# Modulated mixer block: RWKV, LRU and SGU branches, then gated FFN

A Trainium2 kernel in Tile, and a series of changes to it. Each change is traced through the code, then its result is given.

`trunk` handles the sequence as two halves of 512 columns: a mixing loop writes the RWKV, LRU and SGU outputs to the DRAM tile `yd`, and later loops run the output projection, the gated FFN and the final norm. Large products go through `gemm`, where weights and activations are each split into an F32R `hi` and a remainder `lo`, and three matmuls per k accumulate in a PSUM tile. SyncE issues the DMAs, TensorE does the matmuls and most transposes, VectorE, ScalarE and GpSimd share the elementwise work, VectorE runs the scans, and VectorE and ScalarE read PSUM. Activation pairs live in tag "h" (18 slots), tag "h2" (16 slots) and, for the FFN products, tag "ac" (24 slots), and weights stream through "wraw" (3), "wlo" (2) and "whi" (2). Tile derives the semaphores from the tile accesses, and a tile's slot passes on only after every access to it.

## The inputs

The reference program's inputs, by name, type and shape:

~~~text
x: float32 [1, 1024, 1024]
c: float32 [1, 1024]
w_mod: float32 [1, 1024, 6144]
b_mod: float32 [1, 6144]
norm_mix: float32 [1, 1024]
w_in: float32 [1, 1024, 2688]
w_out: float32 [1, 1024, 1024]
sgu_ln_g: float32 [1, 256]
sgu_ln_b: float32 [1, 256]
sgu_w: float32 [1, 4, 128, 128]
sgu_b: float32 [1, 4, 128]
lru_conv_w: float32 [1, 4, 384]
lru_conv_b: float32 [1, 384]
lru_w_a: float32 [1, 6, 64, 64]
lru_b_a: float32 [1, 384]
lru_w_x: float32 [1, 6, 64, 64]
lru_b_x: float32 [1, 384]
lru_lambda: float32 [1, 384]
rwkv_mu: float32 [1, 1408]
rwkv_w0: float32 [1, 384]
rwkv_w2: float32 [1, 64, 384]
rwkv_a0: float32 [1, 384]
rwkv_a2: float32 [1, 64, 384]
rwkv_g2: float32 [1, 128, 384]
rwkv_k_k: float32 [1, 384]
rwkv_k_a: float32 [1, 384]
rwkv_r_k: float32 [1, 6, 64]
rwkv_ln_w: float32 [1, 384]
rwkv_ln_b: float32 [1, 384]
norm_ffn: float32 [1, 1024]
ffn_w_up: float32 [1, 1024, 5632]
ffn_conv_w: float32 [1, 3, 2816]
ffn_conv_b: float32 [1, 2816]
ffn_w_down: float32 [1, 2816, 1024]
norm_final: float32 [1024]
~~~

## The kernel

This version passes the check below.

~~~python
import math
from contextlib import ExitStack
import numpy as np
import concourse.bass as bass
import concourse.tile as tile
from concourse import mybir
from concourse._compat import with_exitstack
F32 = mybir.dt.float32
F32R = mybir.dt.float32r
I32 = mybir.dt.int32
AF = mybir.ActivationFunctionType
ALU = mybir.AluOpType
PSUM = bass.MemoryType.PSUM
DRAM = bass.MemoryType.DRAM
P = 128
D = 1024
S = 1024
H = 512
KT = D // P
D_FF = 2816
FT = D_FF // P
EPS = 1e-6
LN_EPS = 1e-5
GN_EPS = 64e-5
LRU_C = 8.0
KAP = math.exp(-0.5)
_PCOLS = [
    ("c", 8), ("b_mod", 48), ("norm_mix", 8), ("norm_ffn", 8), ("norm_final", 8),
    ("lru_conv_w", 12), ("lru_conv_b", 3), ("lru_b_a", 3), ("lru_b_x", 3), ("lru_lambda", 3),
    ("rwkv_mu", 11), ("rwkv_w0", 3), ("rwkv_a0", 3), ("rwkv_k_k", 3), ("rwkv_k_a", 3),
    ("rwkv_r_k", 3), ("rwkv_ln_w", 3), ("rwkv_ln_b", 3),
    ("ffn_conv_w", 66), ("ffn_conv_b", 22),
]
_POFF = {}
_o = 0
for _n, _w in _PCOLS:
    _POFF[_n] = _o
    _o += _w
NPAR = _o
C_ID, C_M64, C_M128, C_BONE, C_HSEL, C_HM, C_SCAN, C_EYE = 0, 128, 256, 384, 512, 514, 515, 1027
NCONST = 1027 + 128
FBLK = [(0, 5), (5, 10), (10, 14), (14, 18), (18, 22)]
NT2, NTB, NF2 = 10, 9, 7
NWR, NWL, NH = 3, 2, 18
WENG = None
@with_exitstack
def trunk(ctx: ExitStack, tc: tile.TileContext, xT, wmod, w_in, w_v, w_out, w_up, w_down,
          par, const, sgu_ln, sgu_wT, sgu_b, lora, g2w, lruw, outT):
    nc = tc.nc
    V, A, G, T, SY = nc.vector, nc.scalar, nc.gpsimd, nc.tensor, nc.sync
    cp = ctx.enter_context(tc.tile_pool(name="cp", bufs=1))
    wp = ctx.enter_context(tc.tile_pool(name="wp", bufs=2))
    hp = ctx.enter_context(tc.tile_pool(name="hp", bufs=NH))
    drp = ctx.enter_context(tc.tile_pool(name="dr", bufs=1, space=DRAM))
    pr = cp.tile([P, NPAR], F32, name="pr")
    SY.dma_start(pr, par)
    cst = cp.tile([P, NCONST], F32, name="cst")
    SY.dma_start(cst, const)
    def col(name, i=0, n=1):
        return pr[:, _POFF[name] + i: _POFF[name] + i + n]
    ident = cst[:, C_ID:C_ID + P]
    m64 = cst[:, C_M64:C_M64 + P]
    m128 = cst[:, C_M128:C_M128 + P]
    bone = cst[:, C_BONE:C_BONE + P]
    hsel = cst[:, C_HSEL:C_HSEL + 2]
    hm16 = cst[:, C_HM:C_HM + 1]
    scanm = cst[:, C_SCAN:C_SCAN + H]
    ey = cst[:, C_EYE:C_EYE + P]
    ones = cp.tile([P, 1], F32, name="ones")
    G.memset(ones, 1.0)
    modc = cp.tile([P, 48], F32, name="modc")
    sg1 = cp.tile([P, 8], F32, name="sg1")
    sg2 = cp.tile([P, 8], F32, name="sg2")
    cs = cp.tile([P, 8], F32, name="cs")
    A.activation(cs, col("c", 0, 8), AF.Tanh, scale=0.5)
    V.tensor_scalar(cs, cs, 0.5, 0.5, ALU.mult, ALU.add)
    V.tensor_tensor(cs, cs, col("c", 0, 8), ALU.mult)
    omu = cp.tile([P, 11], F32, name="omu")
    V.tensor_scalar(omu, col("rwkv_mu", 0, 11), -1.0, 1.0, ALU.mult, ALU.add)
    hw0 = cp.tile([P, 3], F32, name="hw0")
    V.tensor_scalar(hw0, col("rwkv_w0", 0, 3), 0.5, None, ALU.mult)
    ha0 = cp.tile([P, 3], F32, name="ha0")
    V.tensor_scalar(ha0, col("rwkv_a0", 0, 3), 0.5, None, ALU.mult)
    hbx = cp.tile([P, 3], F32, name="hbx")
    V.tensor_scalar(hbx, col("lru_b_x", 0, 3), 0.5, None, ALU.mult)
    hka = cp.tile([P, 3], F32, name="hka")
    V.tensor_scalar(hka, col("rwkv_k_a", 0, 3), 0.5, None, ALU.mult)
    oka = cp.tile([P, 3], F32, name="oka")
    V.tensor_scalar(oka, hka, -1.0, 1.0, ALU.mult, ALU.add)
    cryC = cp.tile([P, 11], F32, name="cryC")
    cryB = cp.tile([P, 9], F32, name="cryB")
    hlast = cp.tile([P, 3], F32, name="hlast")
    SS = cp.tile([P, 3, 64], F32, name="SS")
    sp4 = cp.tile([P, 3], F32, name="sp4")
    sp8 = cp.tile([P, 3], F32, name="sp8")
    spt = cp.tile([P, 12], F32, name="spt")
    e_, s_, s2_, a_ = spt[:, 0:3], spt[:, 3:6], spt[:, 6:9], spt[:, 9:12]
    lam = col("lru_lambda", 0, 3)
    A.activation(e_, lam, AF.Abs)
    A.activation(e_, e_, AF.Exp, scale=-1.0)
    G.tensor_scalar(s_, e_, 2.0, None, ALU.add)
    V.reciprocal(s_, s_)
    G.tensor_tensor(s_, s_, e_, ALU.mult)
    G.tensor_tensor(s2_, s_, s_, ALU.mult)
    G.memset(a_, 1.0 / 19)
    for n in range(17, 0, -2):
        G.tensor_tensor(a_, a_, s2_, ALU.mult)
        G.tensor_scalar(a_, a_, 1.0 / n, None, ALU.add)
    G.tensor_tensor(a_, a_, s_, ALU.mult)
    G.tensor_scalar(s_, lam, -1.0, 0.0, ALU.mult, ALU.max)
    V.scalar_tensor_tensor(s_, a_, 2.0, s_, ALU.mult, ALU.add)
    G.tensor_scalar(sp8, s_, -LRU_C, None, ALU.mult)
    G.tensor_scalar(sp4, s_, 0.5 * LRU_C, None, ALU.mult)
    def rsqrt(v, n, nm):
        t = cp.tile([P, 3, 16], F32, tag="rsq", name=f"rsq_{nm}", bufs=3)
        y, h, u = t[:, 0, 0:n], t[:, 1, 0:n], t[:, 2, 0:n]
        yi = y.bitcast(I32)
        V.tensor_single_scalar(yi, v.bitcast(I32), 1, ALU.arith_shift_right)
        V.tensor_scalar(yi, yi, -1.0, float(0x5F3759DF), ALU.mult, ALU.add)
        V.tensor_scalar(h, v, -0.5, None, ALU.mult)
        for _ in range(3):
            V.tensor_tensor(u, y, y, ALU.mult)
            V.tensor_tensor(u, u, h, ALU.mult)
            V.scalar_tensor_tensor(y, u, 1.5, y, ALU.add, ALU.mult)
        return y
    def split(src, hi, lo, eng=None):
        A.copy(hi, src)
        (eng or V).tensor_tensor(lo, src, hi.bitcast(F32), ALU.subtract)
    def load_w(src, nm, eng=None):
        k, c = src.shape[-2:]
        n = k * c
        raw = wp.tile([P, 1024], F32, tag="wraw", name=f"wr_{nm}", bufs=NWR)
        lo = wp.tile([P, 1024], F32R, tag="wlo", name=f"wl_{nm}", bufs=NWL)
        hi = wp.tile([P, 1024], F32R, tag="whi", name=f"wh_{nm}", bufs=NWL)
        SY.dma_start(raw[:, :n], src.rearrange("p k c -> p (k c)"))
        split(raw[:, :n], hi[:, :n], lo[:, :n], eng)
        return (hi[:, :n].rearrange("p (k c) -> p k c", c=c),
                lo[:, :n].rearrange("p (k c) -> p k c", c=c))
    def gemm(ps, w, acts):
        hi, lo = w
        for k, (ah, al) in enumerate(acts):
            T.matmul(ps, hi[:, k, :], ah, start=(k == 0), stop=False)
            T.matmul(ps, hi[:, k, :], al, start=False, stop=False)
            T.matmul(ps, lo[:, k, :], ah, start=False, stop=(k == len(acts) - 1))
    def sumsq_bcast(acc, psp, pool, tag, nm, bufs):
        pss = psp.tile([P, H], F32, tag="m", name=f"pss_{nm}")
        for j in range(4):
            T.matmul(pss[:, j:j + 1], acc[:, j * P:(j + 1) * P], ones, start=True, stop=True)
        return rstd_bcast(pss, psp, pool, tag, nm, bufs)
    def rstd_bcast(pss, psp, pool, tag, nm, bufs):
        v = cp.tile([P, 4], F32, tag="rsv", name=f"rsv_{nm}", bufs=2)
        V.tensor_scalar(v, pss[:, 0:4], 1.0 / D, EPS, ALU.mult, ALU.add)
        r = rsqrt(v, 4, nm)
        rb = pool.tile([P, H], F32, tag=tag, name=f"rb_{nm}", bufs=bufs)
        pb = psp.tile([P, H], F32, tag="m", name=f"pb_{nm}")
        for j in range(4):
            T.matmul(pb[:, j * P:(j + 1) * P], r[:, j:j + 1].broadcast_to([P, P]), ident, start=True, stop=True)
        A.copy(rb, pb)
        return rb
    def htile(nm):
        return tuple(hp.tile([P, H], F32R, tag="h", name=f"{nm}{p}") for p in "hl")
    def mod_block(m, pool, wtile, bufs, psp, ap=False):
        acc = pool.tile([P, H], F32, tag="macc", name=f"macc{m}", bufs=bufs)
        for k2 in range(KT // 2):
            wt = wtile(f"wm{m}_{k2}")
            SY.dma_start(wt, wmod[m, k2])
            for j in range(2):
                k = 2 * k2 + j
                if ap:
                    A.activation(acc if k == 0 else wt[:, j, :], wt[:, j, :], AF.Copy, scale=cs[:, k:k + 1])
                    if k:
                        G.tensor_tensor(acc, acc, wt[:, j, :], ALU.add)
                elif k == 0:
                    V.tensor_scalar(acc, wt[:, j, :], cs[:, k:k + 1], None, ALU.mult)
                else:
                    V.scalar_tensor_tensor(acc, wt[:, j, :], cs[:, k:k + 1], acc, ALU.mult, ALU.add)
        ps = psp.tile([P, H], F32, tag="m", name=f"pm{m}")
        for i in range(4):
            T.matmul(ps[:, i:i + 1], acc[:, i * P:(i + 1) * P], ones, start=True, stop=True)
        V.tensor_tensor(modc[:, 4 * m:4 * m + 4], ps[:, 0:4], col("b_mod", 4 * m, 4), ALU.add)
    acp = ctx.enter_context(tc.tile_pool(name="acc", bufs=3, space=PSUM))
    mp = ctx.enter_context(tc.tile_pool(name="mp", bufs=3, space=PSUM))
    p1 = ExitStack()
    chp = p1.enter_context(tc.tile_pool(name="chp", bufs=1, space=PSUM))
    yd = drp.tile([KT, P, S], F32, name="yd")
    rp = ExitStack()
    r1 = rp.enter_context(tc.tile_pool(name="r1", bufs=2, side="right", reuse_waits="tile"))
    r2s = ExitStack()
    def h_tile(f, k, x, rb, hl):
        hi, lo = hl
        sh = modc[:, 2 * k:2 * k + 1]
        V.scalar_tensor_tensor(x, x, sg1[:, k:k + 1], rb, ALU.mult, ALU.mult)
        A.activation(hi, x, AF.Identity, bias=sh)
        V.scalar_tensor_tensor(lo, x, sh, hi.bitcast(F32), ALU.add, ALU.subtract)
        return hl
    acts = [[], []]
    with tc.tile_pool(name="st", bufs=1, reuse_waits="tile") as st:
        xs = []
        pss = mp.tile([P, H], F32, tag="m", name="pss_n10")
        for k in range(KT):
            xk = st.tile([P, H], F32, tag=f"x{k}", name=f"x0{k}")
            SY.dma_start(xk, xT[k * P:(k + 1) * P, 0:H])
            sq = st.tile([P, H], F32, tag="sq", name=f"sqx{k}", bufs=3)
            A.activation(sq, xk, AF.Square)
            for j in range(4):
                T.matmul(pss[:, j:j + 1], sq[:, j * P:(j + 1) * P], ones, start=(k == 0 and j == 0),
                         stop=(k == KT - 1), skip_group_check=True)
            xs.append(xk)
        rb = rstd_bcast(pss, mp, st, "rb", "n10", 1)
        for m in range(4):
            mod_block(m, st, lambda nm: st.tile([P, 2, H], F32, tag="wm", name=nm, bufs=6), 2, mp, m == 2)
            for k in range(2 * m, 2 * m + 2):
                V.scalar_tensor_tensor(sg1[:, k:k + 1], modc[:, 2 * k + 1:2 * k + 2], 1.0, col("norm_mix", k),
                                       ALU.add, ALU.mult)
                acts[0].append(h_tile(0, k, xs[k], rb, htile(f"h0{k}")))
    r2 = r2s.enter_context(tc.tile_pool(name="r2", bufs=1, reuse_waits="tile"))
    lor = r2.tile([P, 384], F32, name="lor")
    SY.dma_start(lor, lora)
    g2s = r2.tile([P, 384], F32, name="g2s")
    SY.dma_start(g2s, g2w)
    lrw = r2.tile([P, 768], F32, name="lrw")
    SY.dma_start(lrw, lruw.rearrange("p a b c -> p (a b c)"))
    lrw = lrw.rearrange("p (a b c) -> p a b c", a=3, b=2)
    swT = r2.tile([P, 512], F32, name="swT")
    SY.dma_start(swT, sgu_wT.rearrange("p a b -> p (a b)"))
    for hh in range(4):
        G.tensor_tensor(swT[:, hh * P:(hh + 1) * P], swT[:, hh * P:(hh + 1) * P], m128, ALU.mult)
    sln = r2.tile([P, 512], F32, name="sln")
    SY.dma_start(sln, sgu_ln.partition_broadcast(P))
    sbb = r2.tile([P, 2, P], F32, name="sbb")
    for hh in range(4):
        SY.dma_start(sbb[64 * (hh % 2):64 * (hh % 2) + 64, hh // 2, :], sgu_b[hh].partition_broadcast(64))
    bonr = r2.tile([P, 3, P], F32, name="bonr")
    for j in range(3):
        G.tensor_scalar(bonr[:, j, :], bone, col("rwkv_r_k", j), None, ALU.mult)
    def t2(nm):
        return r2.tile([P, H], F32, tag="t2", name=nm, bufs=NT2)
    def tb(nm):
        return r2.tile([P, H], F32, tag="tb", name=nm, bufs=NTB)
    def yout(kt, f, src):
        SY.dma_start(yd[kt, :, f * H:f * H + H], src)
    def c_tile(f, wi, idx, o, nm):
        wt = load_w(w_in[wi], f"{nm}{f}", WENG)
        ps = acp.tile([P, H], F32, tag="acc", name=f"pc_{nm}{f}")
        gemm(ps, wt, acts[f])
        mu = col("rwkv_mu", idx)
        A.activation(o, ps, AF.Copy, scale=omu[:, idx:idx + 1])
        V.scalar_tensor_tensor(o[:, 1:H], ps[:, 0:H - 1], mu, o[:, 1:H], ALU.mult, ALU.add)
        if f == 0:
            A.copy(cryC[:, idx:idx + 1], ps[:, H - 1:H])
        else:
            V.scalar_tensor_tensor(o[:, 0:1], cryC[:, idx:idx + 1], mu, o[:, 0:1], ALU.mult, ALU.add)
        return o
    def ch(t):
        return t.rearrange("p (c t) -> p c t", t=64)
    def rwkv(j, f, xwa, sgg):
        jc = slice(j * P, (j + 1) * P)
        n = f"{j}{f}"
        KG = [r1.tile([P, 2, 4, P], F32, tag="KG", name=f"KG{n}{g}", bufs=4) for g in range(2)]
        AK = r1.tile([P, 8, P], F32, tag="AK", name=f"AK{n}")
        KBt = [r1.tile([P, 2, 4, 64], F32, tag="KBt", name=f"KBt{n}{g}", bufs=4) for g in range(2)]
        W = [r1.tile([P, 2, 4, 64], F32, tag="W", name=f"W{n}{g}", bufs=4) for g in range(2)]
        O = r1.tile([P, 4, P], F32, tag="O", name=f"O{n}")
        bv = r1.tile([P, H], F32, tag="bv", name=f"bv{n}")
        gc = r1.tile([P, 8], F32, tag="gc", name=f"gc{n}", bufs=3)
        k = c_tile(f, 2 + 3 * j, 3 + j, t2(f"k{n}"), f"k{j}")
        ps = mp.tile([P, H], F32, tag="m", name=f"pw{n}")
        T.matmul(ps, lor[0:64, jc], xwa[0:64], start=True, stop=True)
        sg = t2(f"sg{n}")
        A.activation(sg, ps, AF.Tanh, scale=0.5, bias=hw0[:, j:j + 1])
        G.tensor_scalar(sg, sg, 0.5, 0.5, ALU.mult, ALU.add)
        cc = t2(f"cc{n}")
        V.tensor_tensor_scan(cc, scanm, sg, 0.0, ALU.mult, ALU.add)
        ps = mp.tile([P, H], F32, tag="m", name=f"pa{n}")
        T.matmul(ps, lor[64:128, jc], xwa[64:128], start=True, stop=True)
        a = t2(f"a{n}")
        A.activation(a, ps, AF.Tanh, scale=0.5, bias=ha0[:, j:j + 1])
        gm = r2.tile([P, 8, 65], F32, tag="gm", name=f"gm{n}", bufs=2)
        G.memset(gm[:, :, 0:1], 1.0)
        A.activation(gm[:, :, 1:65], ch(cc), AF.Exp, scale=-KAP)
        G.tensor_copy(gc.unsqueeze(2), gm[:, :, 64:65])
        A.activation(cc, cc, AF.Exp, scale=KAP)
        kk = t2(f"kk{n}")
        A.activation(kk, k, AF.Square, scale=col("rwkv_k_k", j))
        ps = mp.tile([P, H], F32, tag="m", name=f"pn{n}")
        for i in range(4):
            T.matmul(ps[:, 2 * i:2 * i + 2], kk[:, i * P:(i + 1) * P], hsel, start=True, stop=True)
        rn = r2.tile([P, 8], F32, tag="rn", name=f"rn{n}", bufs=2)
        V.tensor_scalar(rn, ps[:, 0:8], 1e-24, None, ALU.max)
        rn = rsqrt(rn, 8, f"k{n}")
        ps = mp.tile([P, H], F32, tag="m", name=f"pnb{n}")
        for i in range(4):
            for hh in range(2):
                T.matmul(ps[64 * hh:64 * hh + 64, i * P:(i + 1) * P],
                         rn[:, 2 * i + hh:2 * i + hh + 1].broadcast_to([P, 64]), ident, start=True, stop=True)
        V.scalar_tensor_tensor(kk, k, col("rwkv_k_k", j), ps, ALU.mult, ALU.mult)
        A.activation(sg, a, AF.Identity, scale=hka[:, j:j + 1], bias=oka[:, j:j + 1])
        G.tensor_tensor(k, k, sg, ALU.mult)
        KB = r2.tile([P, 8, 2, 64], F32, tag="KB", name=f"KB{n}", bufs=2)
        V.scalar_tensor_tensor(a, a, 1.0, cc, ALU.add, ALU.mult)
        V.scalar_tensor_tensor(KB[:, :, 0, :], ch(a), 0.5, ch(kk), ALU.mult, ALU.mult)
        G.tensor_tensor(KB[:, :, 1, :], ch(k), ch(cc), ALU.mult)
        def to_kg(src, o, t0):
            for g in range(2):
                for hh in range(2):
                    r_ = slice(64 * hh, 64 * hh + 64)
                    (V if hh == 0 else G).tensor_tensor(
                        KG[g][r_, hh, :, o:o + 64], ch(src)[r_, 4 * g:4 * g + 4, :],
                        gm[r_, 4 * g:4 * g + 4, t0:t0 + 64], ALU.mult)
        to_kg(kk, 0, 0)
        r = c_tile(f, 3 + 3 * j, j, t2(f"r{n}"), f"r{j}")
        to_kg(r, 64, 1)
        G.tensor_tensor(k, r, k, ALU.mult)
        for g in range(2):
            for hh in range(2):
                r_ = slice(64 * hh, 64 * hh + 64)
                o_ = slice(64 - 64 * hh, 128 - 64 * hh)
                ps = mp.tile([P, 4, P], F32, tag="m", name=f"pg{n}{g}{hh}")
                for c in range(4):
                    T.matmul(ps[:, c, :], KB[r_, 4 * g + c, :, :].rearrange("p a b -> p (a b)"),
                             KG[g][r_, hh, c, :], start=True, stop=True)
                V.tensor_tensor(AK[r_, 4 * g:4 * g + 4, :], ps[0:64, :, :],
                                m64[0:64, :].unsqueeze(1).broadcast_to([64, 4, P]), ALU.mult)
                V.tensor_tensor(KG[g][o_, hh, :, :], ps[64:128, :, :],
                                m64[64:128, :].unsqueeze(1).broadcast_to([64, 4, P]), ALU.mult)
        dA = drp.tile([8, 2, 4160], F32, tag="dA", name=f"dA{n}", bufs=3)
        for hh in range(2):
            SY.dma_start(dA[:, hh, 0:4096].rearrange("c (s t) -> s c t", t=64), AK[64 * hh:64 * hh + 64, :, 0:64])
        for g in range(2):
            ps = mp.tile([P, 4, P], F32, tag="m", name=f"pt{n}{g}")
            for c in range(4):
                T.transpose(ps[:, c, :], KB[:, 4 * g + c, :, :].rearrange("p a b -> p (a b)"), ident)
            A.copy(KBt[g][:, 0, :, :], ps[:, :, 0:64])
            A.copy(KBt[g][0:64, 1, :, :], ps[64:128, :, 64:128])
            A.copy(KBt[g][64:128, 1, :, :], ps[0:64, :, 64:128])
        v = c_tile(f, 4 + 3 * j, 6 + j, t2(f"v{n}"), f"v{j}")
        ps = mp.tile([P, 4, 2, 64], F32, tag="m", name=f"pv{n}")
        for i in range(4):
            T.transpose(ps[:, i, :, :].rearrange("p a b -> p (a b)"), v[:, i * P:(i + 1) * P], ident)
        for g in range(2):
            for par_ in range(2):
                for hh in range(2):
                    A.copy(W[g][64 - 64 * hh:128 - 64 * hh, hh, par_:4:2, :],
                           ps[64 * par_:64 * par_ + 64, 2 * g:2 * g + 2, hh, :])
        ps = mp.tile([P, H], F32, tag="m", name=f"pbn{n}")
        T.matmul(ps, bonr[:, j, :], k, start=True, stop=True)
        V.tensor_tensor(bv, v, ps, ALU.mult)
        def lanes():
            LA = r2.tile([P, 16, 16], F32, tag="LA", name=f"LA{n}", bufs=2)
            LX = r2.tile([P, 8, 16], F32, tag="LX", name=f"LX{n}", bufs=2)
            LT = r2.tile([P, 128], F32, tag="LT", name=f"LT{n}", bufs=2)
            blk = dA.rearrange("c h (b x) -> (c h b) x", x=1040)[:, 0:1024].rearrange("u (s t) -> u s t", t=64)
            for qq in range(2):
                SY.dma_start(LA[64 * qq:64 * qq + 64], blk[:, 0:16, 0:16])
            G.tensor_copy(LX.rearrange("p a b -> p (a b)"), ey)
            for i in range(15):
                m, w = i // 2 + 1, 15 - i
                tmp = LT[:, 0:m * w].rearrange("p (a b) -> p a b", b=w)
                V.tensor_tensor(tmp, LX[:, 0:m, i:i + 1].broadcast_to([P, m, w]),
                                LA[:, i:i + 1, i + 1:16].broadcast_to([P, m, w]), ALU.mult)
                V.tensor_tensor(LX[:, 0:m, i + 1:16], LX[:, 0:m, i + 1:16], tmp, ALU.subtract)
            V.tensor_scalar(LX, LX, -1.0, None, ALU.mult)
            for qq in range(2):
                SY.dma_start(blk[:, qq:16:2, 0:16], LX[64 * qq:64 * qq + 64])
            for hh in range(2):
                SY.dma_start(AK[64 * hh:64 * hh + 64, :, 0:64],
                             dA[:, hh, 0:4096].rearrange("c (s t) -> s c t", t=64))
        def chain():
            X1 = r2.tile([P, 8, 32], F32, tag="X1", name=f"X1{n}")
            Z = r2.tile([P, 8, 32], F32, tag="Z", name=f"Z{n}")
            for q in range(4):
                b0, c0 = 32 * q, 32 * (q % 2)
                V.transpose(X1[b0:b0 + 32, :, :], AK[b0:b0 + 32, :, c0:c0 + 32])
            ps = mp.tile([P, 8, 64], F32, tag="m", name=f"pz{n}")
            for c in range(8):
                for q in range(4):
                    b0, c0 = 32 * q, 32 * (q % 2)
                    T.matmul(ps[b0:b0 + 32, c, 0:16], AK[b0:b0 + 16, c, c0:c0 + 32], X1[b0:b0 + 16, c, 0:16],
                             start=True, stop=True, tile_position=(b0, b0))
            A.activation(Z[:, :, 0:16], ps[:, :, 0:16], AF.Copy, scale=hm16)
            for c in range(8):
                for q in range(4):
                    b0, c0 = 32 * q, 32 * (q % 2)
                    T.matmul(ps[b0:b0 + 16, c, 16:32], Z[b0:b0 + 32, c, 0:16], AK[b0:b0 + 32, c, c0 + 16:c0 + 32],
                             start=True, stop=True, tile_position=(b0, b0))
            for q in range(4):
                b0, c0 = 32 * q, 32 * (q % 2)
                A.copy(AK[b0:b0 + 16, :, c0 + 16:c0 + 32], ps[b0:b0 + 16, :, 16:32])
            for hh in range(2):
                V.transpose(X1[64 * hh:64 * hh + 32, :, :], AK[64 * hh:64 * hh + 32, :, 0:32])
            ps = mp.tile([P, 8, 64], F32, tag="m", name=f"py{n}")
            for c in range(8):
                for hh in range(2):
                    b0 = 64 * hh
                    T.matmul(ps[b0 + 32:b0 + 64, c, 0:32], AK[b0:b0 + 32, c, 32:64], X1[b0:b0 + 32, c, :],
                             start=True, stop=True)
            A.copy(Z[32:64], ps[32:64, :, 0:32])
            A.copy(Z[96:128], ps[96:128, :, 0:32])
            for c in range(8):
                for hh in range(2):
                    b0 = 64 * hh
                    T.matmul(ps[b0:b0 + 32, c, 32:64], Z[b0 + 32:b0 + 64, c, :], AK[b0 + 32:b0 + 64, c, 32:64],
                             start=True, stop=True)
            A.copy(AK[0:32, :, 32:64], ps[0:32, :, 32:64])
            A.copy(AK[64:96, :, 32:64], ps[64:96, :, 32:64])
            for hh in range(2):
                r_ = slice(64 * hh, 64 * hh + 64)
                if f == 0:
                    G.memset(W[0][r_, hh, 0, :], 0.0)
                else:
                    G.tensor_copy(W[0][r_, hh, 0, :], SS[r_, j, :])
            for c in range(8):
                g, ci = c // 4, c % 4
                Q = [chp.tile([P, H], F32, tag=f"q{hh}", name=f"q{hh}_{n}{c}") for hh in range(2)]
                Y = r1.tile([P, 64], F32, tag="Y", name=f"Y{n}{c}")
                lastc = f == 1 and c == 7
                for hh in range(2):
                    T.matmul(Q[hh][:, 0:64], KG[g][:, hh, ci, :], W[g][:, hh, ci, :], start=True, stop=True)
                if not lastc:
                    for hh in range(2):
                        r_ = slice(64 * hh, 64 * hh + 64)
                        T.matmul(Q[hh][r_, 128:192], ident[r_, r_], W[g][r_, hh, ci, :], start=False, stop=True,
                                 skip_group_check=True)
                V.tensor_copy(Y[0:64], Q[0][0:64, 0:64])
                A.copy(Y[64:128], Q[1][0:64, 0:64])
                for hh in range(2):
                    r_ = slice(64 * hh, 64 * hh + 64)
                    T.matmul(Q[hh][r_, 64:128], AK[r_, c, 0:64], Y[r_], start=False, stop=True, skip_group_check=True)
                V.tensor_copy(W[g][0:64, 0, ci, :], Q[0][0:64, 64:128])
                A.copy(W[g][64:128, 1, ci, :], Q[1][64:128, 64:128])
                if not lastc:
                    for hh in range(2):
                        r_ = slice(64 * hh, 64 * hh + 64)
                        T.matmul(Q[hh][r_, 128:192], KBt[g][:, hh, ci, :], W[g][:, hh, ci, :], start=False, stop=True,
                                 skip_group_check=True)
                    for hh in range(2):
                        r_ = slice(64 * hh, 64 * hh + 64)
                        dst = SS[r_, j, :] if c == 7 else W[(c + 1) // 4][r_, hh, (c + 1) % 4, :]
                        if hh == 0:
                            V.tensor_scalar(dst, Q[hh][r_, 128:192], gc[r_, c:c + 1], None, ALU.mult)
                        else:
                            A.activation(dst, Q[hh][r_, 128:192], AF.Copy, scale=gc[r_, c:c + 1])
                for hh in range(2):
                    r_ = slice(64 * hh, 64 * hh + 64)
                    T.matmul(Q[hh][64:128, 0:64], AK[r_, c, 64:128], W[g][r_, hh, ci, :], start=False, stop=True,
                             skip_group_check=True)
                oc = O[64 * (c % 2):64 * (c % 2) + 64, c // 2, :].rearrange("p (a b) -> p a b", b=64)
                for hh in range(2):
                    A.copy(oc[:, hh, :], Q[hh][64:128, 0:64])
        def finish():
            bs = r1.tile([P, 8, 6], F32, tag="bs", name=f"bs{n}")
            mv = r1.tile([P, 8, 2], F32, tag="mv", name=f"mv{n}")
            Ov = O.rearrange("p a (h v) -> p (a h) v", v=64)
            for i in range(8):
                V.bn_stats(bs[:, i, :], Ov[:, i, :])
                V.bn_aggr(mv[:, i, :], bs[:, i, :])
            rs = r1.tile([P, 8], F32, tag="rsg", name=f"rsg{n}")
            V.tensor_scalar(rs.unsqueeze(2), mv[:, :, 1:2], GN_EPS, None, ALU.add)
            rs = rsqrt(rs, 8, f"o{n}")
            for i in range(8):
                V.tensor_scalar(Ov[:, i, :], Ov[:, i, :], mv[:, i, 0:1], rs[:, i:i + 1], ALU.subtract, ALU.mult)
            ps = mp.tile([P, H], F32, tag="m", name=f"po{n}")
            for i in range(4):
                T.transpose(ps[:, i * P:(i + 1) * P], O[:, i, :], ident)
            o = r2.tile([P, H], F32, tag="o", name=f"o{n}", bufs=1)
            A.activation(o, ps, AF.Identity, scale=col("rwkv_ln_w", j), bias=col("rwkv_ln_b", j))
            V.tensor_tensor(o, o, bv, ALU.add)
            ps = mp.tile([P, H], F32, tag="m", name=f"pgt{n}")
            T.matmul(ps, g2s[:, jc], sgg, start=True, stop=True)
            V.tensor_tensor(o, o, ps, ALU.mult)
            yout(5 + j, f, o)
        return lanes, chain, finish
    def lru(i, f):
        n = f"{i}{f}"
        wt = load_w(w_in[11 + 2 * i], f"xr{n}", WENG)
        taps = [col("lru_conv_w", 3 * q + i) for q in range(4)]
        ps = acp.tile([P, H], F32, tag="acc", name=f"pb{n}")
        gemm(ps, wt, acts[f])
        o = tb(f"xr{n}")
        A.activation(o, ps, AF.Identity, scale=taps[3], bias=col("lru_conv_b", i))
        for d in range(1, 4):
            V.scalar_tensor_tensor(o[:, d:H], ps[:, 0:H - d], taps[3 - d], o[:, d:H], ALU.mult, ALU.add)
            if f:
                V.scalar_tensor_tensor(o[:, 0:d], cryB[:, 3 * i + 3 - d:3 * i + 3], taps[3 - d], o[:, 0:d],
                                       ALU.mult, ALU.add)
        if f == 0:
            A.copy(cryB[:, 3 * i:3 * i + 3], ps[:, H - 3:H])
        r = tb(f"rg{n}")
        ig = tb(f"ig{n}")
        def gates():
            ps = mp.tile([P, H], F32, tag="m", name=f"pra{n}")
            T.matmul(ps, lrw[:, i, 0, :], o, start=True, stop=True)
            A.activation(r, ps, AF.Sigmoid, bias=col("lru_b_a", i))
            ps = mp.tile([P, H], F32, tag="m", name=f"pix{n}")
            T.matmul(ps, lrw[:, i, 1, :], o, start=True, stop=True)
            A.activation(ig, ps, AF.Tanh, scale=0.5, bias=hbx[:, i:i + 1])
            V.scalar_tensor_tensor(o, ig, 1.0, o, ALU.add, ALU.mult)
        def decay():
            A.activation(ig, r, AF.Exp, scale=sp8[:, i:i + 1])
            A.activation(r, r, AF.Tanh, scale=sp4[:, i:i + 1])
            V.scalar_tensor_tensor(r, ig, 1.0, r, ALU.add, ALU.mult)
            V.scalar_tensor_tensor(ig, r, 2.0, r, ALU.subtract, ALU.mult)
        def scan():
            A.activation(ig, ig, AF.Sqrt, scale=-0.25)
            A.activation(r, r, AF.Identity, scale=-1.0, bias=1.0)
            G.tensor_tensor(ig, ig, o, ALU.mult)
            V.tensor_tensor_scan(o, r, ig, 0.0 if f == 0 else hlast[:, i:i + 1], ALU.mult, ALU.add)
            if f == 0:
                G.tensor_copy(hlast[:, i:i + 1], o[:, H - 1:H])
        def gate():
            wt = load_w(w_in[12 + 2 * i], f"yg{n}", WENG)
            ps = acp.tile([P, H], F32, tag="acc", name=f"pyg{n}")
            gemm(ps, wt, acts[f])
            yg = tb(f"yg{n}")
            A.activation(yg, ps, AF.Gelu_apprx_tanh)
            G.tensor_tensor(o, o, yg, ALU.mult)
            yout(2 + i, f, o)
        return gates, decay, scan, gate
    def sgu(f):
        wv = [load_w(w_v[0], f"v0{f}", WENG), load_w(w_v[1], f"v1{f}", WENG)]
        zs = []
        bs = r2.tile([P, 4, 6], F32, tag="sbs", name=f"sbs{f}")
        mv = r2.tile([P, 4, 2], F32, tag="smv", name=f"smv{f}")
        for n in range(4):
            ps = acp.tile([P, H], F32, tag="acc", name=f"pav{f}{n}")
            ns = slice(n * P, (n + 1) * P)
            for k in range(KT):
                ah, al = acts[f][k]
                hi, lo = wv[k // 4][0][:, k % 4, :], wv[k // 4][1][:, k % 4, :]
                T.matmul(ps[:, 0:256], ah[:, ns], hi, start=(k == 0), stop=False)
                T.matmul(ps[:, 0:256], ah[:, ns], lo, start=False, stop=False)
                T.matmul(ps[:, 0:256], al[:, ns], hi, start=False, stop=(k == KT - 1))
            if n % 2 == 0:
                zs.append(tb(f"sv{f}{n}"))
            zz = zs[-1][:, (n % 2) * 256:(n % 2) * 256 + 256]
            A.activation(zz, ps[:, 0:256], AF.Gelu_apprx_tanh)
            V.bn_stats(bs[:, n, :], zz)
            V.bn_aggr(mv[:, n, :], bs[:, n, :])
        rs = r2.tile([P, 4], F32, tag="srs", name=f"srs{f}")
        V.tensor_scalar(rs.unsqueeze(2), mv[:, :, 1:2], LN_EPS, None, ALU.add)
        rs = rsqrt(rs, 4, f"a{f}")
        for n in range(4):
            z = zs[n // 2][:, (n % 2) * 256:(n % 2) * 256 + 256]
            V.tensor_scalar(z, z, mv[:, n, 0:1], rs[:, n:n + 1], ALU.subtract, ALU.mult)
        for z in zs:
            zv = z.rearrange("p (a b) -> p a b", b=256)
            V.tensor_tensor(zv, zv, sln[:, 0:256].unsqueeze(1).broadcast_to([P, 2, 256]), ALU.mult)
            G.tensor_tensor(zv, zv, sln[:, 256:512].unsqueeze(1).broadcast_to([P, 2, 256]), ALU.add)
        for i in range(2):
            wt = load_w(w_in[17 + i], f"u{i}{f}", WENG)
            ps = acp.tile([P, H], F32, tag="acc", name=f"pu{i}{f}")
            gemm(ps, wt, acts[f])
            u = tb(f"u{i}{f}")
            A.activation(u, ps, AF.Gelu_apprx_tanh)
            ps = mp.tile([P, H], F32, tag="m", name=f"pmx{i}{f}")
            for n in range(4):
                z = zs[n // 2][:, (n % 2) * 256:(n % 2) * 256 + 256]
                for hh in range(2):
                    hd = 2 * i + hh
                    T.matmul(ps[64 * hh:64 * hh + 64, n * P:(n + 1) * P], z[:, hd * 64:hd * 64 + 64],
                             swT[:, hd * P:(hd + 1) * P], start=True, stop=True)
            o = tb(f"ya{i}{f}")
            V.tensor_tensor(o.rearrange("p (n t) -> p n t", t=P), ps.rearrange("p (n t) -> p n t", t=P),
                            sbb[:, i:i + 1, :].broadcast_to([P, 4, P]), ALU.add)
            G.tensor_tensor(o, o, u, ALU.mult)
            yout(i, f, o)
    modq = list(range(4, 12))
    def mod_rest(n):
        for _ in range(n):
            mod_block(modq.pop(0), r2, lambda nm: wp.tile([P, 2, H], F32, tag="wraw", name=nm, bufs=NWR), 1, mp)
    for f in range(2):
        if f == 1:
            for k in range(KT):
                x = tb(f"x1{k}")
                SY.dma_start(x, xT[k * P:(k + 1) * P, H:S])
                acts[1].append(h_tile(1, k, x, rb1, htile(f"h1{k}")))
        xwa = r2.tile([P, H], F32, tag="xwa", name=f"xwa{f}", bufs=1)
        c_tile(f, 0, 9, xwa, "xwa")
        A.activation(xwa[0:64], xwa[0:64], AF.Tanh)
        sgg = r2.tile([P, H], F32, tag="sgg", name=f"sgg{f}", bufs=2)
        c_tile(f, 1, 10, sgg, "xg")
        A.activation(sgg, sgg, AF.Tanh, scale=0.5)
        G.tensor_scalar(sgg, sgg, 0.5, 0.5, ALU.mult, ALU.add)
        L0, M0, E0 = rwkv(0, f, xwa, sgg)
        L0()
        if f == 0:
            acc = r2.tile([P, H], F32, name="sacc")
            for k in range(KT):
                x = tb(f"xs1{k}")
                SY.dma_start(x, xT[k * P:(k + 1) * P, H:S])
                A.activation(acc if k == 0 else x, x, AF.Square)
                if k:
                    G.tensor_tensor(acc, acc, x, ALU.add)
            rb1 = sumsq_bcast(acc, mp, r2, "rb", "n11", 1)
        L1, M1, E1 = rwkv(1, f, xwa, sgg)
        M0()
        L1()
        b0 = lru(0, f)
        L2, M2, E2 = rwkv(2, f, xwa, sgg)
        E0()
        M1()
        L2()
        mod_rest(2)
        b1 = lru(1, f)
        b2 = lru(2, f)
        for st_ in range(3):
            for b in (b0, b1, b2):
                b[st_]()
        E1()
        M2()
        for b in (b0, b1, b2):
            b[3]()
        mod_rest(1)
        sgu(f)
        mod_rest(1)
        E2()
    r2s.close()
    f1 = ctx.enter_context(tc.tile_pool(name="f1", bufs=1, reuse_waits="tile"))
    V.scalar_tensor_tensor(sg2, modc[:, 32:40], 1.0, col("norm_ffn", 0, 8), ALU.add, ALU.mult)
    def f2(nm):
        return f1.tile([P, H], F32, tag="f2", name=nm, bufs=NF2)
    def pair(f, nm):
        if f == 0:
            return htile(nm)
        return tuple(f1.tile([P, H], F32R, tag="h2", name=f"{nm}{p}", bufs=16) for p in "hl")
    x1 = [[None] * KT, [None] * KT]
    acts2 = [[], []]
    for f in range(2):
        fs = slice(f * H, f * H + H)
        ya = []
        for k in range(KT):
            hi, lo = pair(f, f"y{f}{k}")
            yr = f2(f"yr{f}{k}")
            SY.dma_start(yr, yd[k, :, fs])
            split(yr, hi, lo)
            ya.append((hi, lo))
        acc = f1.tile([P, H], F32, tag="sacc", name=f"sa2{f}", bufs=2)
        for k in range(KT):
            x = f1.tile([P, H], F32, tag="x1", name=f"x1_{f}{k}", bufs=16)
            SY.dma_start(x, xT[k * P:(k + 1) * P, fs])
            x1[f][k] = x
            wt = load_w(w_out[k], f"wo{f}{k}")
            ps = acp.tile([P, H], F32, tag="acc", name=f"po{f}{k}")
            gemm(ps, wt, ya)
            V.scalar_tensor_tensor(x, ps, modc[:, 16 + k:17 + k], x, ALU.mult, ALU.add)
            sq = f2(f"sq2{f}{k}")
            A.activation(sq, x, AF.Square)
            if k == 0:
                G.tensor_copy(acc, sq)
            else:
                V.tensor_tensor(acc, acc, sq, ALU.add)
        rb = sumsq_bcast(acc, mp, f1, "rb", f"n2{f}", 2)
        for k in range(KT):
            hn = f2(f"hn{f}{k}")
            sh = modc[:, 24 + k:25 + k]
            V.scalar_tensor_tensor(hn, x1[f][k], sg2[:, k:k + 1], rb, ALU.mult, ALU.mult)
            hi, lo = pair(f, f"g{f}{k}")
            A.activation(hi, hn, AF.Identity, bias=sh)
            V.scalar_tensor_tensor(lo, hn, sh, hi.bitcast(F32), ALU.add, ALU.subtract)
            acts2[f].append((hi, lo))
        if f == 0:
            rp.close()
            p1.close()
            fa2 = ctx.enter_context(tc.tile_pool(name="fa2", bufs=1, side="right", reuse_waits="tile"))
    def ffn_up(ft):
        out = [tuple(fa2.tile([P, H], F32R, tag="ac", name=f"ac{ft}{f}{p}", bufs=24) for p in "hl") for f in range(2)]
        wg = load_w(w_up[ft], f"ug{ft}")
        carry = f1.tile([P, 2], F32, tag="cryf", name=f"cf{ft}", bufs=2)
        taps = [col("ffn_conv_w", 22 * n + ft) for n in range(3)]
        gs = []
        for f in range(2):
            ps = acp.tile([P, H], F32, tag="acc", name=f"pg{ft}{f}")
            gemm(ps, wg, acts2[f])
            g = f2(f"g{ft}{f}")
            A.activation(g, ps, AF.Identity, scale=taps[2], bias=col("ffn_conv_b", ft))
            for d in range(1, 3):
                V.scalar_tensor_tensor(g[:, d:H], ps[:, 0:H - d], taps[2 - d], g[:, d:H], ALU.mult, ALU.add)
                if f:
                    V.scalar_tensor_tensor(g[:, 0:d], carry[:, 2 - d:2], taps[2 - d], g[:, 0:d], ALU.mult, ALU.add)
            if f == 0:
                A.copy(carry, ps[:, H - 2:H])
            A.activation(g, g, AF.Silu)
            gs.append(g)
        wv = load_w(w_up[FT + ft], f"uv{ft}")
        for f in range(2):
            ps = acp.tile([P, H], F32, tag="acc", name=f"pv{ft}{f}")
            gemm(ps, wv, acts2[f])
            V.tensor_tensor(gs[f], gs[f], ps, ALU.mult)
            split(gs[f], *out[f])
        return out
    def down(b, k, f, blk, wd):
        ps = acp.tile([P, H], F32, tag="acc", name=f"pd{b}{k}{f}")
        gemm(ps, wd, [t[f] for t in blk])
        x = x1[f][k]
        V.scalar_tensor_tensor(x, ps, modc[:, 40 + k:41 + k], x, ALU.mult, ALU.add)
    fa = {0: ffn_up(0)}
    for b, (g0, g1) in enumerate(FBLK):
        last = b == len(FBLK) - 1
        for ft in range(g0, g1):
            if ft not in fa:
                fa[ft] = ffn_up(ft)
        if not last:
            fa[g1] = ffn_up(g1)
        blk = [fa.pop(ft) for ft in range(g0, g1)]
        if not last:
            for k in range(KT):
                wd = load_w(w_down[k][:, g0:g1, :], f"wd{b}{k}")
                for f in range(2):
                    down(b, k, f, blk, wd)
    for f in range(2):
        acc = f1.tile([P, H], F32, tag="sacc", name=f"sa3{f}", bufs=2)
        for k in range(KT):
            wd = load_w(w_down[k][:, g0:g1, :], f"wd{b}{f}{k}")
            down(b, k, f, blk, wd)
            sq = f2(f"sq3{f}{k}")
            A.activation(sq, x1[f][k], AF.Square)
            if k == 0:
                V.tensor_copy(acc, sq)
            else:
                V.tensor_tensor(acc, acc, sq, ALU.add)
        rb = sumsq_bcast(acc, mp, f1, "rb", f"n3{f}", 2)
        for k in range(KT):
            o = f2(f"of{f}{k}")
            V.scalar_tensor_tensor(o, x1[f][k], col("norm_final", k), rb, ALU.mult, ALU.mult)
            SY.dma_start(outT[k * P:(k + 1) * P, f * H:f * H + H], o)
def _tiles(w, n):
    k = w.shape[0] // P
    return np.ascontiguousarray(w.reshape(k, P, n, P).transpose(2, 1, 0, 3))
def _mod_order(w):
    w = w.reshape(-1, 48, P)
    order = [(n % 2) * 8 + n // 2 for n in range(16)] + list(range(16, 48))
    return w[:, order].reshape(-1, 48 * P)
def layout(i):
    a = {}
    a["xT"] = i["x"][0].T
    wm = i["w_mod"][0]
    a["wmod"] = _mod_order(wm).reshape(4, 2, P, 12, H).transpose(3, 0, 2, 1, 4)
    t = _tiles(i["w_in"][0], 21)
    c = 10
    order = [c + 9, c + 10]
    for j in range(3):
        order += [c + 3 + j, c + j, c + 6 + j]
    for j in range(3):
        order += [4 + j, 7 + j]
    order += [0, 1]
    a["w_in"] = np.stack([t[n] for n in order])
    a["w_v"] = i["w_in"][0][:, 256:512].reshape(2, 4, P, 256).transpose(0, 2, 1, 3)
    a["w_out"] = _tiles(i["w_out"][0], 8)
    a["w_up"] = _tiles(i["ffn_w_up"][0], 44)
    a["w_down"] = _tiles(i["ffn_w_down"][0], 8)
    cols = []
    for n, w in _PCOLS:
        v = np.asarray(i[n])
        cols.append((_mod_order(v) if n == "b_mod" else v).reshape(w, P).T)
    a["par"] = np.concatenate(cols, axis=1)
    cst = np.zeros((P, NCONST), np.float32)
    r = np.arange(P)
    cst[:, C_ID:C_ID + P] = np.eye(P)
    s64 = r[:, None] % 64
    t64 = np.arange(64)[None]
    cst[:, C_M64:C_M64 + 64] = s64 < t64
    cst[:, C_M64 + 64:C_M64 + P] = s64 <= t64
    cst[:, C_M128:C_M128 + P] = r[:, None] <= r[None]
    cst[:, C_BONE:C_BONE + P] = (r[:, None] // 64) == (r[None] // 64)
    cst[:, C_HSEL:C_HSEL + 2] = (r[:, None] // 64) == np.arange(2)[None]
    cst[:, C_SCAN:C_SCAN + H] = (np.arange(H) % 64 != 0)[None]
    cst[:, C_HM] = r % 32 >= 16
    e = np.zeros((2, 64, 8, 16), np.float32)
    for q in range(2):
        for m in range(8):
            e[q, :, m, 2 * m + q] = 1.0
    cst[:, C_EYE:C_EYE + P] = e.reshape(P, P)
    a["const"] = cst
    a["sgu_ln"] = np.concatenate([i["sgu_ln_g"][0], i["sgu_ln_b"][0]])
    a["sgu_wT"] = i["sgu_w"][0].transpose(2, 0, 1)
    a["sgu_b"] = i["sgu_b"][0]
    a["lora"] = np.concatenate([i["rwkv_w2"][0], i["rwkv_a2"][0]], axis=0)
    a["g2w"] = i["rwkv_g2"][0]
    lw = np.zeros((P, 3, 2, P), np.float32)
    for m, n in enumerate(("lru_w_a", "lru_w_x")):
        for b in range(6):
            o = 64 * (b % 2)
            lw[o:o + 64, b // 2, m, o:o + 64] = i[n][0][b]
    a["lruw"] = lw
    return {k: np.ascontiguousarray(v) for k, v in a.items()}
_ORDER = ["xT", "wmod", "w_in", "w_v", "w_out", "w_up", "w_down", "par", "const",
          "sgu_ln", "sgu_wT", "sgu_b", "lora", "g2w", "lruw"]
def kernel(**inputs):
    import concourse.bacc as _bacc
    from concourse.bass_utils import run_bass_kernel_spmd as _run
    nc = _bacc.Bacc("TRN2", target_bir_lowering=False, num_devices=1)
    host = layout({k: np.asarray(v) for k, v in inputs.items()})
    arrays, args = {}, []
    for name in _ORDER:
        a = host[name]
        arrays[f"in_{name}_dram"] = a
        args.append(nc.dram_tensor(f"in_{name}_dram", a.shape, mybir.dt.from_np(a.dtype), kind="ExternalInput").ap())
    args.append(nc.dram_tensor("out_0_dram", (D, S), F32, kind="ExternalOutput").ap())
    with tile.TileContext(nc) as tc:
        trunk(tc, *args)
    r = _run(nc, [arrays], core_ids=[0])
    return np.ascontiguousarray(r.results[0]["out_0_dram"].T).reshape(1, S, D)
~~~

## The check

Each version is built for the chip and then run in the instruction-level simulator with its race detector on. The run must end, and the outputs must be finite and agree with the reference within bounds. A version can fail by a data race (a PSUM bank conflict among them), a semaphore race, a deadlock, NaN or inf, wrong values, a read of memory that it has not written, or a refusal by the build. The simulator fills memory that was never written with NaN and refuses most reads of bytes that still belong to an earlier tile. Tile gives a tile its slot at its first write; tiles of one tag take their slots in the order in which the code first writes them, while other ready work may be reordered; a deadlock over slots is found when the kernel is built.

## Change 1, to the kernel above

~~~diff
--- before.py
+++ after.py
@@ -629,9 +629,9 @@
         fs = slice(f * H, f * H + H)
         ya = []
         for k in range(KT):
-            hi, lo = pair(f, f"y{f}{k}")
             yr = f2(f"yr{f}{k}")
             SY.dma_start(yr, yd[k, :, fs])
+            hi, lo = htile(f"y{f}{k}")
             split(yr, hi, lo)
             ya.append((hi, lo))
         acc = f1.tile([P, H], F32, tag="sacc", name=f"sa2{f}", bufs=2)
~~~

The y operands of the output projection now come from `htile` in both passes, each taken after the load of `yr`, while the normalized pairs still come from `pair`. Two things are to be checked: whether the 18 slots of tag "h" can serve the second pass's y tiles while `acts2[0]` still awaits its readers in `ffn_up`, and whether each `yr` is held until `split` has read it.

Tag "h" has NH = 18 slots. In pass f = 0 the y tiles take 16 and give them up after the eighth `gemm(ps, wt, ya)`; `pair(0, ...)` then writes the 16 tiles of `acts2[0]` in the same tag. Their readers are the gemms on `acts2[f]` in `ffn_up`, up to ft = 21, so all 16 stay held through pass f = 1. The first y pair of that pass takes the last 2 slots, and the `hi` tile of the second pair waits for a tile of `acts2[0]`.

Each `yr` keeps one of 7 "f2" slots until `split` has read it; the first is freed and the other seven fit, so this tag does not start the trouble.

Every projection gemm accumulates over all eight pairs, so the weights of k = 0 and k = 1 keep both "whi" slots. Raw weights k = 2, 3, 4 then keep the three "wraw" slots, because `A.copy(hi, src)` for k = 2 has no "whi" slot. The `ffn_up` weights come later in both tags. Thus y waits for `acts2[0]`, that for `ffn_up`, that for the projection weights, and those for y.

Verdict: it deadlocks.

Result: the version deadlocked.

~~~text
DeadlockException: Deadlock detected!
Tile wh_wo12_6138 (needed by I-6140, InstTensorCopy from kernel.py::127) is waiting for a slot of tag 'whi' of pool 'wp' (bufs=2); all of that tag's slots are held by wh_wo10_6064, wh_wo11_6101.
Tile wr_wo15_6247 (needed by I-6250, InstDMACopy from kernel.py::135) is waiting for a slot of tag 'wraw' of pool 'wp' (bufs=3); all of that tag's slots are held by wr_wo12_6136, wr_wo13_6173, wr_wo14_6210.
Tile y11h_6019 (needed by I-6021, InstTensorCopy from kernel.py::127) is waiting for a slot of tag 'h' of pool 'hp' (bufs=18); all of that tag's slots are held by g00h_5960, g00l_5961, g01h_5966, g01l_5967, g02h_5972, g02l_5973, g03h_5978, g03l_5979, g04h_5984, g04l_5985, g05h_5990, g05l_5991, g06h_5996, g06l_5997, g07h_6002, g07l_6003, y10h_6013, y10l_6014.
[cut]
~~~

## Change 2, to the kernel above

~~~diff
--- before.py
+++ after.py
@@ -629,9 +629,9 @@
         fs = slice(f * H, f * H + H)
         ya = []
         for k in range(KT):
-            hi, lo = pair(f, f"y{f}{k}")
             yr = f2(f"yr{f}{k}")
             SY.dma_start(yr, yd[k, :, fs])
+            hi, lo = htile(f"y{f}{k}")
             split(yr, hi, lo)
             ya.append((hi, lo))
         acc = f1.tile([P, H], F32, tag="sacc", name=f"sa2{f}", bufs=2)
@@ -652,11 +652,14 @@
         rb = sumsq_bcast(acc, mp, f1, "rb", f"n2{f}", 2)
         for k in range(KT):
             hn = f2(f"hn{f}{k}")
-            sh = modc[:, 24 + k:25 + k]
-            V.scalar_tensor_tensor(hn, x1[f][k], sg2[:, k:k + 1], rb, ALU.mult, ALU.mult)
-            hi, lo = pair(f, f"g{f}{k}")
-            A.activation(hi, hn, AF.Identity, bias=sh)
-            V.scalar_tensor_tensor(lo, hn, sh, hi.bitcast(F32), ALU.add, ALU.subtract)
+            V.tensor_tensor(hn, x1[f][k], rb, ALU.mult)
+            A.activation(hn, hn, AF.Identity, scale=sg2[:, k:k + 1], bias=modc[:, 24 + k:25 + k])
+            if f == 0:
+                hi = f1.tile([P, H], F32R, tag="h2", name=f"g{k}h", bufs=16)
+                lo = f1.tile([P, H], F32R, tag="h2", name=f"g{k}l", bufs=16)
+            else:
+                hi, lo = htile(f"g1{k}")
+            split(hn, hi, lo)
             acts2[f].append((hi, lo))
         if f == 0:
             rp.close()
~~~

The y pairs now come from `htile` in both passes, the normalized pairs from tag "h2" in the first pass and `htile` in the second, and the normalization is rewritten to end in `split`. Two things are to be checked: whether tag "h" frees enough of its 18 slots for each successive group of pairs, and whether `hn` holds the scaled and shifted value when `split` reads it.

Tag "h" now serves, in code order, h0, h1, y0, y1 and g1, at 16 tiles a group in 18 slots. The last reader of h1 is the second `gemm(ps, wt, acts[f])` over u in `sgu(1)`, ahead of y0. The last reader of y0 is the k = 7 projection gemm of pass 0, ahead of y1; that of y1 is the k = 7 gemm of pass 1, ahead of the g1 loop. The long-lived `acts2[0]` sits in "h2", 16 tiles in 16 slots, and no other tile asks for that tag. `acts2[1]` keeps 16 "h" slots through `ffn_up`, which requests none. Each slot wait therefore points to earlier code, so no circle forms.

`V.tensor_tensor(hn, x1[f][k], rb, ALU.mult)` writes x times rb. The ACTIVATE then reads and writes `hn` at the same elements, with `scale=sg2[:, k:k + 1]` and `bias=modc[:, 24 + k:25 + k]`, giving the scaled and shifted value. Both reads of `hn` in `split` depend on that write, and `hn` keeps its "f2" slot until the subtraction has read it. `hi` plus `lo` represents the same normalized value.

Verdict: it passes the check.

Result: the version passed the check.

## Change 3, to the kernel above

~~~diff
--- before.py
+++ after.py
@@ -567,7 +567,7 @@
     modq = list(range(4, 12))
     def mod_rest(n):
         for _ in range(n):
-            mod_block(modq.pop(0), r2, lambda nm: wp.tile([P, 2, H], F32, tag="wraw", name=nm, bufs=NWR), 1, mp)
+            mod_block(modq.pop(0), r2, lambda nm: wp.tile([P, 2, H], F32R, tag="wlo", name=nm, bufs=NWL).bitcast(F32), 1, mp)
     for f in range(2):
         if f == 1:
             for k in range(KT):
~~~

The weight blocks that `mod_rest` streams now use tag "wlo", with two buffers and an F32 view, in place of tag "wraw". Two things are to be checked: whether the two "wlo" slots can pass between `load_w` and `mod_block` in code order without a circular wait, and whether the F32 view covers the same bytes and layout that `mod_block` loads and reads.

`modq` holds blocks 4 to 11, and `mod_rest` takes 2 + 1 + 1 of them per half, each with four loads: 32 tiles join tag "wlo". Inside `mod_block` a tile is written by one DMA and read by two VectorE instructions before the next is requested. In `c_tile` and `lru`, each `load_w` is followed by the gemm that ends its use. The most that code order keeps live is two, for `wv` in `sgu`, whose last reads come before `load_w(w_in[17 + i], ...)`, with no `mod_rest` call between. The readers of a `mod_block` tile need `cs`, its DMA, the sum so far in `acc` and the single "macc" slot, whose previous holder is last read by four earlier matmuls. Every wait points backward, and two slots suffice.

A `load_w` tile in "wlo" is [P, 1024] F32R, 4096 bytes per partition; [P, 2, H] is 2 × 512 × 4 = 4096 bytes. `.bitcast(F32)` keeps the 4-byte element and the shape, so the DMA of `wmod[m, k2]` fills exactly what `wt[:, j, :]` reads. With `ap` False nothing else writes `wt`. The matmuls of `mod_block` read `acc` and `ones`, both F32 tiles, and never this one.

Verdict: it passes the check.

Result: the version passed the check.
